# A change to a kernel

A Trainium2 kernel in raw Bass. Each change is traced through the code before it is run; then its result is given, and at the end why.

## The inputs

From the reference program:

~~~python
D_MODEL = 1024
BATCH = 1
SEQ = 1024
DEPTH = 2
CHUNK = 64
Q_BLOCK = 128
HEAD_DIM = 64
EPS = 1e-5
NEG = -1e30
A_HEADS = 4
A_V_DIM = 2 * HEAD_DIM
B_HEADS = 4
B_KV_HEADS = 2
B_GROUP = B_HEADS // B_KV_HEADS
B_WINDOW = 128
B_WIN_CHUNKS = B_WINDOW // CHUNK
C_HEADS = 4
N_ALIBI = A_HEADS + B_HEADS
D_MIX = A_HEADS * A_V_DIM + B_HEADS * HEAD_DIM + C_HEADS * HEAD_DIM
D_FF = 4 * D_MODEL
SPLIT_SIZES = (
    A_HEADS * 2 * HEAD_DIM,
    A_HEADS * 2 * HEAD_DIM,
    A_HEADS * A_V_DIM,
    B_HEADS * HEAD_DIM,
    B_KV_HEADS * HEAD_DIM,
    B_KV_HEADS * HEAD_DIM,
    C_HEADS * HEAD_DIM,
    C_HEADS * HEAD_DIM,
    C_HEADS * HEAD_DIM,
    C_HEADS,
)
D_IN = sum(SPLIT_SIZES)
kernel_name = "hybrid_diff_swa_sink_fox_block"
_drawn_inputs = setup_inputs
def setup_inputs(seed: int = 0) -> dict:
    key = jax.random.key(seed)
    ks = jax.random.split(key, 13)
    nrm = jax.random.normal
    f32 = jnp.float32
    x = nrm(ks[0], (BATCH, SEQ, D_MODEL), f32)
    w_in = nrm(ks[1], (DEPTH, D_MODEL, D_IN), f32) * D_MODEL ** -0.5
    a_lambda = 0.1 * nrm(ks[2], (DEPTH, 4, HEAD_DIM), f32)
    a_subln = 1.0 + 0.02 * nrm(ks[3], (DEPTH, A_V_DIM), f32)
    b_sinks = 0.5 * nrm(ks[4], (DEPTH, B_HEADS), f32)
    c_fbias = 3.0 + 0.5 * nrm(ks[5], (DEPTH, C_HEADS), f32)
    w_out = nrm(ks[6], (DEPTH, D_MIX, D_MODEL), f32) * D_MIX ** -0.5
    g_mix = 1.0 + 0.02 * nrm(ks[7], (DEPTH, D_MODEL), f32)
    g_mlp = 1.0 + 0.02 * nrm(ks[8], (DEPTH, D_MODEL), f32)
    w_up = nrm(ks[9], (DEPTH, D_MODEL, D_FF), f32) * D_MODEL ** -0.5
    w_down = nrm(ks[10], (DEPTH, D_FF, D_MODEL), f32) * D_FF ** -0.5
    g_final = 1.0 + 0.02 * nrm(ks[11], (D_MODEL,), f32)
    return {"x": x, "w_in": w_in, "a_lambda": a_lambda, "a_subln": a_subln, "b_sinks": b_sinks,
            "c_fbias": c_fbias, "w_out": w_out, "g_mix": g_mix, "g_mlp": g_mlp,
            "w_up": w_up, "w_down": w_down, "g_final": g_final}
def setup_inputs(seed=0):
    import zlib
    import numpy as np
    out = dict(_drawn_inputs(seed))
    spreads = {}
    factors = {'a_subln': 4.618, 'b_sinks': 37.517, 'g_final': 23.147, 'c_fbias': 22.976, 'g_mlp': 4.792}
    for name, (base, spread) in spreads.items():
        noise = np.random.default_rng([zlib.crc32(name.encode()), seed]).standard_normal(out[name].shape)
        drawn = base * np.exp(spread * noise) if base else spread * noise
        out[name] = __import__('jax').numpy.asarray(drawn.astype(out[name].dtype))
    for name, factor in factors.items():
        out[name] = (out[name] * factor).astype(out[name].dtype)
    return out
~~~

## The kernel

This version passes the check below. Parts that the changes do not touch are left out, as marked.

~~~python
import math
from contextlib import ExitStack
import numpy as np
import concourse.bass as bass
from concourse import mybir
F32 = mybir.dt.float32
F32R = mybir.dt.float32r
ALU = mybir.AluOpType
ACT = mybir.ActivationFunctionType
AX = mybir.AxisListType
P = 128
BANK = 512
KB = 1024
class Half:
    def __init__(self, index, step, units, slab=None, side=0):
        self.index, self.step, self.units, self.slab, self.side = index, step, units, slab, side
        self.blocks = sum(n for _, _, n in units)
        self.last = False
        self.used = None
        self.frees = 0
class Slot:
    def __init__(self, step, first, half):
        self.step, self.first, self.half = step, first, half
        self.values = None
# ... lines 25 to 30 stand in the diff
def hybrid_encoder(nc, x, w_in, a_lambda, a_subln, b_sinks, c_fbias, w_out, g_mix, g_mlp,
                   w_up, w_down, g_final, out):
    _, S, D = x.shape
    DEPTH = w_in.shape[0]
    HD = a_lambda.shape[2]
# ... lines 36 to 41 left out
    NQ = S // P
    GROUPS = F // D
    assert (S, D, HD, F) == (1024, 1024, 64, 4096) and NC == 8 and NQ == 8 and DEPTH == 2
    OFF_AK = AH * 2 * HD
    OFF_AV = 2 * OFF_AK
    OFF_BQ = OFF_AV + AH * 2 * HD
    OFF_BK = OFF_BQ + BH * HD
    OFF_BV = OFF_BK + BH * HD // 2
    OFF_CQ = OFF_BV + BH * HD // 2
    OFF_CK = OFF_CQ + CH * HD
    OFF_CV = OFF_CK + CH * HD
    OFF_CF = OFF_CV + CH * HD
# ... lines 54 to 56 left out
    ORDER = [("B", 0), ("B", 1), ("C", 0), ("C", 1), ("A", 0), ("A", 1), ("A", 2), ("A", 3)]
    PAIRS = len(ORDER)
# ... lines 59 to 61 left out
    SLOPES = [(SLOPE_B[n], SLOPE_B[2 + n]) if g == "B" else (1.0, 1.0) if g == "C" else (SLOPE_A[n],) * 2
              for g, n in ORDER]
    Q, K, V_ = 0, 1, 2
    SLABS = [None, (0, Q), (0, K), (0, V_), (1, Q), (2, K), (2, Q), (2, V_)]
    for p in range(3, PAIRS):
        SLABS += [(p, Q), (p, K), (p, V_)]
# ... lines 68 to 70 left out
    LATE = 6
# ... lines 72 to 79 left out
    NTURNS = sum(1 for s in SLABS if s and s[1] == V_)
    def slab_of(p, kind):
        return SLABS.index((0 if ORDER[p][0] == "B" and kind != Q else p, kind))
    def q_slot(p):
        return p % 2
    def kv_slot(p):
        return 0 if ORDER[p][0] == "B" else (p + 1) % 2
# ... lines 87 to 89 left out
    def window(t):
        p, i = t // NQ, t % NQ
        blocks = min(i + 1, 2) if ORDER[p][0] == "B" else i + 1
# ... lines 93 to 102 left out
    halves, slots = [], []
    def add_half(step, units, slab=None, side=0):
        halves.append(Half(len(halves), step, units, slab, side))
        return halves[-1]
    for t in range(NT + 1):
        mine = []
        if t:
            grp, b = ORDER[(t - 1) // NQ][0], window(t - 1)[1]
            if grp == "A":
                mine = [add_half(t - 1, [(0, at, min(4, b - at))]) for at in range(0, b, 4)]
            elif 2 * b <= 4:
                mine = [add_half(t - 1, [(0, 0, b), (1, 0, b)])]
            else:
                mine = [add_half(t - 1, [(j, at, min(4, b - at))]) for j in range(2) for at in range(0, b, 4)]
            mine[-1].last = True
        for slab in MIX_AT.get(t, []):
            mine += [add_half(None, [(0, 4 * side, 4)], slab, side) for side in range(2)]
        for k, half in enumerate(mine or [None]):
            slots.append(Slot(t, k == 0, half))
    MIX_LAST = [add_half(None, [(0, 4 * side, 4)], NC - 1, side) for side in range(2)]
    NHALF = len(halves)
    assert NHALF % 2 == 0
    mix_ready = {}
    used = 0
    for h in halves:
        if h.slab is None:
            h.used = used
            used += 1
            same = [o.used + 1 for o in halves[:h.index] if o.slab is None and (o.index - h.index) % 2 == 0]
# ... lines 132 to 134 left out
    NUSED = used
    mix_slot = {s.half.slab: n for n, s in enumerate(slots) if s.half and s.half.slab is not None}
    todo = [(s, c) for s in range(4, IN) for c in range(NC)] + [(OUT + k, c) for k in range(NPARTIAL) for c in range(LATE)]
    held = 0
    for t in range(NT):
        now = [(n, s) for n, s in enumerate(slots) if s.step == t]
        held += PIECES[t // NQ][t % NQ]
        total = held
        for k, (n, s) in enumerate(now):
            if s.turns_v is not None:
                continue
            for _ in range(held - total + -(-total * (k + 1) // len(now))):
                if not todo or (todo[0][0] == OUT and n < mix_slot[todo[0][1]] + 2):
                    break
                s.pieces.append(todo.pop(0))
                held -= 1
                if not todo or todo[0][0] != s.pieces[-1][0]:
                    s.ends = s.pieces[-1][0]
                    if s.ends < IN and SLABS[s.ends][1] == V_:
# ... lines 154 to 159 stand in the diff
    for n, s in enumerate(slots):
# ... lines 161 to 167 stand in the diff
            slots[n + 2 if n2 == EXTRA + 1 else n].split.append(n2)
            if last.ends + 2 == EXTRA - 1:
                extra = slots[n + 3]
        last = s
    extra.split.append(EXTRA)
    for n, s in enumerate(slots):
        if s.ends is not None and s.ends < IN:
            p, kind = SLABS[s.ends]
            if kind == V_:
                assert p < 3 or max(m for m, o in enumerate(slots) if o.values and o.values.step // NQ == p - 2) < n + 1
                assert n + 1 <= min(m for m, o in enumerate(slots) if o.step == NQ * p)
            else:
                assert p < 2 or (p, kind) == (2, K) or s.step >= NQ * (p - 1)
                assert n + 2 <= min(m for m, o in enumerate(slots) if o.step == NQ * p), (n, p, kind)
    for t in range(NT):
        now = [s for s in slots if s.step == t and (s.half is None or s.half.slab is None)]
        wide = phases(t) == 2
        for j in range(2):
            at = (j + 2 if len(now) >= 4 else j) if wide else 0
            now[min(at, len(now) - 1)].exps.append(j)
# ... lines 188 to 193 left out
    x_saved = nc.dram_tensor("x_saved", (P, NC, S), F32, kind="Internal").ap()
    cum_saved = nc.dram_tensor("cum_saved", (DEPTH, CH * S), F32, kind="Internal").ap()
    with ExitStack() as ctx:
        def sem(name):
            return ctx.enter_context(nc.semaphore(name))
        base = (nc.sbuf_base + 31) // 32 * 32
        def place(name, shape, offset, dtype=F32):
            return nc.alloc_sbuf_tensor_at(name, shape, dtype, offset=base + offset)
        W_AT, REGION_AT, PT_AT = 0, (20 * KB, 84 * KB), 148 * KB
        TMP_AT, RMS_AT, GATE_AT, X_AT, T_AT = 156 * KB, 160 * KB, 164 * KB, 168 * KB, 200 * KB
        w_raw = place("w_raw", [P, NC, P], W_AT)
        w_hi = place("w_hi", [P, 2, NC, P], W_AT + 4 * KB, F32R)
        w_lo = place("w_lo", [P, 2, NC, P], W_AT + 12 * KB, F32R)
        wide_hi = [place(f"wide_hi{r}", [P, NC, S], REGION_AT[r], F32R) for r in range(2)]
        wide_lo = [place(f"wide_lo{r}", [P, NC, S], REGION_AT[r] + 32 * KB, F32R) for r in range(2)]
        q_his = [place(f"q_hi{r}", [P, 2, S], REGION_AT[r], F32R) for r in range(2)]
        q_los = [place(f"q_lo{r}", [P, 2, S], REGION_AT[r] + 8 * KB, F32R) for r in range(2)]
        k_his = [place(f"k_hi{r}", [P, 2, S], REGION_AT[r] + 16 * KB, F32R) for r in range(2)]
        k_los = [place(f"k_lo{r}", [P, 2, S], REGION_AT[r] + 24 * KB, F32R) for r in range(2)]
        v_partss = [place(f"v_parts{r}", [P, 2, NQ, 2, P], REGION_AT[r] + 32 * KB, F32R) for r in range(2)]
        probss = [place(f"probs{r}", [P, 4, S], REGION_AT[r] + 48 * KB) for r in range(2)]
        first_rows = place("first_rows", [P, NQ, D], REGION_AT[1])
# ... lines 216 to 223 stand in the diff
        lam_raw = place("lam_raw", [P, DEPTH * 4 * HD], PT_AT + 4 * KB)
        lam_prod_place = place("lam_prod", [P, DEPTH * 2 * HD], PT_AT + 6 * KB)
        sq_sum = place("sq_sum", [P, S], TMP_AT)
        part = place("part", [P, S], TMP_AT)
# ... lines 228 to 233 stand in the diff
        cursor = [T_AT]
        def small(name, shape, dtype=F32):
            t = place(name, shape, cursor[0], dtype)
            cursor[0] += (4 * int(np.prod(shape[1:])) + 31) // 32 * 32
            assert base + cursor[0] <= nc.sbuf_usable_end
            return t
        ident_raw = place("ident_raw", [P, P], PT_AT + 7 * KB)
        ident_r = small("ident_r", [P, P], F32R)
        ident = ident_r[:].bitcast(F32)
# ... lines 243 to 271 left out
        par_raw = place("par_raw", [64, P], TMP_AT)
        ps = [ctx.enter_context(nc.psum_tensor(f"ps{i}", [P, 2 * BANK], F32)) for i in range(4)]
# ... lines 274 to 294 left out
        part_hi = sem("part_hi")
# ... lines 296 to 305 left out
        max_done = sem("max_done")
        exp_done = sem("exp_done")
        combined = sem("combined")
        inv_ready = sem("inv_ready")
        turned = sem("turned")
# ... lines 311 to 316 stand in the diff
        o_var = sem("o_var")
        o_rms = sem("o_rms")
        o_inv_done = sem("o_inv_done")
        o_scaled = sem("o_scaled")
        y_ready = sem("y_ready")
# ... lines 322 to 336 left out
        def at_slab(half):
            return slice(half.side * BANK, (half.side + 1) * BANK)
        @block.sync
        def _(sp):
# ... lines 341 to 358 left out
            for l in range(DEPTH):
                win = w_dram(w_in, l)
                def load_proj(s):
                    if s == 0:
                        return load(l, s, halves_of(win[:, :, D_IN - P:D_IN]))
                    p, kind = SLABS[s]
                    grp, n = ORDER[p]
                    if grp == "B" and kind == Q:
                        at = OFF_BQ + HD * n
                        return load(l, s, [(w_raw[:, :, g * HD:(g + 1) * HD],
                                            win[:, :, at + 2 * HD * g:at + 2 * HD * g + HD]) for g in range(2)])
# ... lines 370 to 373 left out
                if l == 0:
                    sp.dma_start(lam_raw[:], a_lambda.rearrange("(o l) k d -> o (l k d)", o=1).to_broadcast([P, DEPTH * 4 * HD])).then_inc(bc_loaded, 16)
# ... lines 376 to 416 left out
        def _(pool):
# ... lines 418 to 429 left out
            def norm_squares(n):
                for k in range(NC):
# ... lines 432 to 437 left out
                    else:
                        pool.wait_ge(sq_added, NC * n + k)
                        nc.gpsimd.tensor_tensor(sq_sum[:], sq_sum[:], ring[k % 2][:], ALU.add).then_inc(sq_added, 1)
            for l in range(DEPTH):
                def low_weights(n):
                    pool.wait_ge(w_hi_done, LOADS * l + n + 1)
                    j = w_slot(l, load_done(n))
                    nc.gpsimd.tensor_tensor(w_lo[:, j], w_raw[:], w_hi[:, j].bitcast(F32), ALU.subtract).then_inc(w_split, 1)
# ... lines 446 to 459 left out
                nc.gpsimd.tensor_tensor(xw_lo[:].rearrange("p i k n -> p (i k) n"), w_raw[:, 0:2 * NPARTIAL],
                                        xw_hi[:].rearrange("p i k n -> p (i k) n").bitcast(F32),
                                        ALU.subtract).then_inc(w_split, 1)
# ... lines 463 to 467 left out
        def _(act):
            A = nc.scalar
            def split_load(l, n):
                act.wait_ge(w_loaded, 32 * LOADS * l + 32 * n + 32)
                if n == EXTRA:
                    A.activation(xw_hi[:].rearrange("p i k n -> p (i k) n"), w_raw[:, 0:2 * NPARTIAL],
                                 ACT.Copy).then_inc(w_hi_done, 1)
# ... lines 475 to 478 left out
                A.activation(w_hi[:, w_slot(l, d)], w_raw[:], ACT.Copy).then_inc(w_hi_done, 1)
            def prepare(n, k, c, h_hi, gain, square=True):
                A.activation(h_hi[:, c], xt[:, c], ACT.Copy,
# ... lines 482 to 488 left out
            def root_mean_square(n):
                act.wait_ge(ss_done, n + 1)
                A.activation(rms_col[:], ps[2][:, 0:NQ], ACT.Sqrt, bias=eps[:, 0:1], scale=1.0 / D).then_inc(rms_done, 1)
            def rms_to_rows(n):
                act.wait_ge(rms_spread, n + 1)
                A.activation(inv_rms[:], ps[2][:], ACT.Copy).then_inc(rms_out, 1)
# ... lines 495 to 502 left out
            for c in range(NC):
                act.wait_ge(x_ready, c + 1)
                A.activation(wide_hi[0][:, c], xt[:, c], ACT.Copy, scale=param[:, c:c + 1]).then_inc(h_hi_done, 1)
# ... lines 506 to 508 left out
                if c >= NC // 2:
                    for b in range(2):
                        first_squares(2 * (c - NC // 2) + b)
            act.drain()
            A.activation(rms_col[:], row_sq[:], ACT.Sqrt, bias=eps[:, 0:1], scale=1.0 / D).then_inc(rms_done, 1)
# ... lines 514 to 523 stand in the diff
                    act.wait_ge(evacuated, EVACS * l + s + 1)
                    dst = q_hi[:, q_slot(p)] if kind == Q else k_hi[:, kv_slot(p)]
                    A.activation(dst, part[:], ACT.Copy).then_inc(part_hi, 1)
                if l:
                    root_mean_square(2 * l - 1)
# ... lines 529 to 550 left out
                def exponentials(t, j):
                    p, i = t // NQ, t % NQ
                    grp, n = ORDER[p]
                    width, at = window(t)[1] * P, (2 * t + j) % 8
                    act.wait_ge(max_done, NT * l + t + 1)
                    total = a_sum[:, n * NQ + i:n * NQ + i + 1] if grp == "A" and j == 0 else row_sum[:, at:at + 1]
                    sl = slope[:, 2 * p + j:2 * p + j + 1]
                    e = A.activation(probs[:, (2 * t + j) % 4, 0:width], probs[:, (2 * t + j) % 4, 0:width], ACT.Exp,
                                     bias=neg_max[:, at:at + 1], scale=sl, accum_out=total)
                    if grp == "B":
                        e = A.activation(sink_exp[:, at:at + 1], sink[:, 4 * l + 2 * p + j:4 * l + 2 * p + j + 1], ACT.Exp,
                                         bias=neg_max[:, at:at + 1], scale=sl)
                    e.then_inc(exp_done, 1)
                def half_high(half):
                    act.wait_ge(turned, NHALF * l + half.index + 1)
                    bank = bank_of(l, half)
                    src = ps[2][:, BANK * bank:BANK * bank + half.blocks * P]
                    if half.slab is not None:
                        c = chunk_of(half.slab)
                        A.activation(wide_hi[here][:, half.slab, at_slab(half)], src, ACT.Copy,
                                     scale=mix_gain[:, NC * l + c:NC * l + c + 1]).then_inc(pt_hi_done, 1)
                        return
                    if NUSED * l + half.frees:
                        act.wait_ge(pt_used, NUSED * l + half.frees)
                    A.activation(pt_hi[:, bank, 0:half.blocks], src.rearrange("p (b q) -> p b q", q=P),
                                 ACT.Copy).then_inc(pt_hi_done, 1)
                def finish_o(t):
                    p, i = t // NQ, t % NQ
                    grp, n = ORDER[p]
                    act.wait_ge(o_summed, NT * l + t + 1)
                    if grp == "A":
                        if NQ * (AH * l + n) + i:
                            act.wait_ge(o_squared, NQ * (AH * l + n) + i)
                        A.activation(o_junk[:], o_out[:, p, i * P:(i + 1) * P], ACT.Square,
                                     accum_out=o_sq[:, n * NQ + i:n * NQ + i + 1]).then_inc(o_squared, 1)
                        return
                    act.wait_ge(inv_ready, NQ * FIRST_A * l + t + 1)
                    for j in range(2):
                        at = i * P + (HD * n if grp == "B" else HD * j)
                        o = o_out[:, j if grp == "B" else p, at:at + HD]
                        e = A.activation(o, o, ACT.Copy, scale=inv_sum[:, (2 * t + j) % 8:(2 * t + j) % 8 + 1])
                    e.then_inc(o_normed, 1)
# ... lines 593 to 595 left out
                for s in slots:
                    if s.ended is not None and s.ended < IN:
                        part_high(s.ended)
                    ahead = s.half and s.half.slab is None and s.step % NQ >= 4
                    if ahead:
# ... lines 601 to 608 stand in the diff
                        split_load(l, n)
                    if s.step in SCALE_AT and s.first:
                        rms_of_heads(*SCALE_AT[s.step])
                if slots[-1].summed is not None:
                    finish_o(slots[-1].summed)
                finish_o(NT - 1)
# ... lines 615 to 617 left out
                h_hi = wide_hi[there]
# ... lines 619 to 626 left out
                def next_weights(k, j):
                    act.wait_ge(w_loaded, 32 * (LOADS * l + FFN_LOAD + 2) + 32 * k + 32)
                    act.wait_ge(slab_done, DONE * l + FFN_DONE + 1 + k)
                    A.activation(w_hi[:, w_slot(l, FFN_DONE + j)], w_raw[:], ACT.Copy).then_inc(w_hi_done, 1)
                def hidden(g, m, j):
# ... lines 632 to 634 left out
                    A.activation(u_hi[:, 2 * m + j], ring[j][:], ACT.Copy).then_inc(relu_sq, 1)
# ... lines 636 to 648 left out
                for k in range(NC):
                    act.wait_ge(evacuated, EVACS * l + FFN_EVAC + 16 * (GROUPS - 1) + NC + k + 1)
                    if l + 1 < DEPTH:
                        prepare(2 * l + 1, k, k, wide_hi[there], 2 * NC * (l + 1) + k)
                        spill(k)
                    elif k:
# ... lines 655 to 663 left out
            for c in range(NC):
# ... lines 665 to 668 left out
                A.activation(turn_in[c % 2][:], xt[:, c], ACT.Copy,
                             scale=param[:, 2 * DEPTH * NC + c:2 * DEPTH * NC + c + 1]).then_inc(y_ready, 1)
        @block.vector
        def _(dve):
# ... lines 673 to 675 left out
            for q, (s_lo, s_hi) in enumerate(SLOPES):
                for j, s in enumerate((s_lo, s_hi)):
                    V.memset(slope[:, 2 * q + j:2 * q + j + 1], s)
                    V.memset(neg_slope[:, 2 * q + j:2 * q + j + 1], -s)
                    V.memset(q_scale[j * HD:(j + 1) * HD, q:q + 1], HD ** -0.5 / s)
# ... lines 681 to 690 left out
            V.tensor_copy(param[:], ps[1][:, 0:64])
# ... lines 692 to 695 left out
            def split_load(l, n):
                dve.wait_ge(w_hi_done, LOADS * l + n + 1)
                j = w_slot(l, load_done(n))
                V.tensor_tensor(w_lo[:, j], w_raw[:], w_hi[:, j].bitcast(F32), ALU.subtract).then_inc(w_split, 1)
            def h_low(count, hi, lo, c, gain):
                dve.wait_ge(h_hi_done, count)
                V.scalar_tensor_tensor(out=lo[:, c], in0=xt[:, c], scalar=param[:, gain:gain + 1],
                                       in1=hi[:, c].bitcast(F32), op0=ALU.mult, op1=ALU.subtract).then_inc(h_split, 1)
# ... lines 704 to 706 left out
            for c in range(NC):
                dve.wait_ge(x_turned, c + 1)
                V.tensor_copy(xt[:, c], ps[2 + c % 2][:]).then_inc(x_ready, 1)
                if c:
                    h_low(c, wide_hi[0], wide_lo[0], c - 1, c - 1)
                if c in (1, 4):
                    split_load(0, c // 4)
            h_low(NC, wide_hi[0], wide_lo[0], NC - 1, NC - 1)
# ... lines 715 to 721 stand in the diff
                        dve.wait_ge(split_done, NSPLIT * l + s - 1)
                    p, kind = SLABS[s]
                    src = ps[s % 2 if s < 4 else 1]
                    if kind == Q:
                        e = V.scalar_tensor_tensor(out=part[:], in0=src[:], scalar=q_scale[:, p:p + 1], in1=inv_rms[:],
                                                   op0=ALU.mult, op1=ALU.mult)
                    else:
                        e = V.tensor_tensor(part[:], src[:], inv_rms[:], ALU.mult)
                    e.then_inc(evacuated, 1)
# ... lines 731 to 737 stand in the diff
                        e = V.tensor_tensor(q_lo[:, q_slot(p)], part[:], q_hi[:, q_slot(p)].bitcast(F32), ALU.subtract)
                    else:
                        e = V.tensor_tensor(k_lo[:, kv_slot(p)], part[:], k_hi[:, kv_slot(p)].bitcast(F32), ALU.subtract)
                    e.then_inc(split_done, 1)
# ... lines 742 to 744 left out
                V.tensor_tensor(cum[96:P], ps[0][96:P], inv_rms[96:P], ALU.mult).then_inc(evacuated, 1)
# ... lines 746 to 749 left out
                V.tensor_scalar(g_in, g_in, param[96:P, NPAR + DEPTH + l:NPAR + DEPTH + l + 1], 0.0, ALU.add, ALU.min)
                V.drain()
                V.tensor_tensor(g_tmp, g_tmp, g_in, ALU.subtract)
                V.drain()
                V.tensor_tensor_scan(g_in, ones[96:P, 0:1].to_broadcast([32, S]), g_tmp, 0.0, ALU.mult, ALU.add)\
# ... lines 755 to 759 left out
                if l == 0:
                    dve.wait_ge(bc_loaded, 32)
                    lam4 = lam_raw[:].rearrange("p (a k d) -> p a k d", k=2, d=HD)
                    lam_prod = lam_prod_place[:].rearrange("p (a d) -> p a d", d=HD)
                    V.tensor_tensor(lam_prod, lam4[:, :, 0], lam4[:, :, 1], ALU.mult)
                    V.drain()
                    V.tensor_reduce(lam_dot[:], lam_prod, AX.X, ALU.add).then_inc(setup_dve, 1)
                    for n in range(DEPTH):
                        for p in range(2):
                            for j in range(2):
                                at = 4 * n + 2 * p + j
                                h = 2 * j + p
                                V.tensor_scalar(sink[:, at:at + 1], sink_raw[:, n * BH + h:n * BH + h + 1], 1.0 / SLOPE_B[h],
# ... lines 773 to 779 left out
                def lambdas():
                    dve.wait_ge(setup_act, 1)
                    for n in range(DEPTH):
                        lam_init = 0.8 - 0.6 * math.exp(-0.3 * n)
                        V.tensor_tensor(neg_lam[:, n:n + 1], lam_dot[:, 2 * n + 1:2 * n + 2], lam_dot[:, 2 * n:2 * n + 1],
                                        ALU.subtract)
                        V.drain()
                        V.tensor_scalar(neg_lam[:, n:n + 1], neg_lam[:, n:n + 1], -lam_init, None, ALU.add)
                    V.drain()
                def biased_max(t, ph):
                    p, i = t // NQ, t % NQ
                    grp, n = ORDER[p]
                    k0, blocks = window(t)
# ... lines 793 to 803 left out
                    for j in range(2):
                        if grp == "A":
                            bias = far[:, S - width + key0:S - width + key1]
                        elif grp == "B":
# ... lines 808 to 810 left out
                        e = V.tensor_tensor_reduce(out=probs[:, (2 * t + j) % 4, key0:key1],
                                                   in0=ps[0][:, BANK * j:BANK * j + key1 - key0], in1=bias, scale=1.0,
                                                   scalar=row_max[:, a + j:a + j + 1] if ph else -3e38,
                                                   op0=ALU.add, op1=ALU.max, accum_out=to[:, a + j:a + j + 1])
# ... lines 815 to 819 left out
                    if grp == "B":
                        for j in range(2):
                            at = 4 * l + 2 * p + j
                            e = V.tensor_scalar(neg_max[:, a + j:a + j + 1], row_max[:, a + j:a + j + 1], sink[:, at:at + 1],
# ... lines 824 to 827 left out
                def combine(t):
                    p, i = t // NQ, t % NQ
                    n = ORDER[p][1]
# ... lines 831 to 837 left out
                    V.scalar_tensor_tensor(out=probs[:, (2 * t) % 4, 0:width], in0=probs[:, (2 * t + 1) % 4, 0:width],
                                           scalar=lam_ratio[:, c:c + 1], in1=probs[:, (2 * t) % 4, 0:width],
                                           op0=ALU.mult, op1=ALU.add).then_inc(combined, 1)
                def invert_sums(t):
                    c = (2 * t) % 8
                    dve.wait_ge(exp_done, 2 * NT * l + 2 * t + 2)
                    if ORDER[t // NQ][0] == "B":
                        V.tensor_tensor(row_sum[:, c:c + 2], row_sum[:, c:c + 2], sink_exp[:, c:c + 2], ALU.add)
                        V.drain()
                    V.reciprocal(inv_sum[:, c:c + 2], row_sum[:, c:c + 2]).then_inc(inv_ready, 1)
                def half_low(half):
                    dve.wait_ge(pt_hi_done, NHALF * l + half.index + 1)
                    bank = bank_of(l, half)
                    src = ps[2][:, BANK * bank:BANK * bank + half.blocks * P]
                    if half.slab is not None:
                        c = chunk_of(half.slab)
                        V.scalar_tensor_tensor(out=wide_lo[here][:, half.slab, at_slab(half)], in0=src,
                                               scalar=mix_gain[:, NC * l + c:NC * l + c + 1],
                                               in1=wide_hi[here][:, half.slab, at_slab(half)].bitcast(F32),
                                               op0=ALU.mult, op1=ALU.subtract).then_inc(pt_split, 1)
# ... lines 858 to 863 stand in the diff
                    dve.wait_ge(pt_used, NUSED * l + max(h.used + 1 for h in halves if h.step == t))
                    at = BANK * (t % 2)
                    if grp == "A":
                        V.tensor_reduce(o_out[:, p, i * P:(i + 1) * P],
# ... lines 868 to 873 stand in the diff
                    else:
                        dst = o_out[:, p, i * P:(i + 1) * P].rearrange("p (m e) -> p m e", e=HD)
                    V.tensor_reduce(dst, both, AX.X, ALU.add).then_inc(o_summed, 1)
                def variances(n0, n1):
                    dve.wait_ge(o_squared, NQ * AH * l + NQ * n1)
# ... lines 879 to 882 left out
                    V.scalar_tensor_tensor(out=o_inv[:, h], in0=o_sq[:, h], scalar=1.0 / P, in1=o_inv[:, h],
                                           op0=ALU.mult, op1=ALU.add).then_inc(o_var, 1)
# ... lines 885 to 887 left out
                def add_out(k):
                    dve.wait_ge(x_back[k], 16 * (l + 1))
                    dve.wait_ge(slab_done, DONE * l + OUT + k + 1)
                    V.tensor_tensor(xt[:, k], ps[1][:], xt[:, k], ALU.add).then_inc(evacuated, 1)
                dve.wait_ge(x_spilled, 16 * NC * (l + 1))
                for s in slots:
                    t = s.step
# ... lines 895 to 898 left out
                    if s.first and t:
                        if ORDER[(t - 1) // NQ][0] == "A":
# ... lines 901 to 903 left out
                    if s.turns_v is not None:
# ... lines 905 to 907 left out
                    if s.ended is not None and s.ended < IN and s.turns_v is None:
                        part_low(s.ended)
                    if s.ends is not None:
                        if s.ends < IN:
                            evacuate(s.ends)
                        else:
# ... lines 914 to 921 stand in the diff
                        variances(*SCALE_AT[t])
                    if t - 1 in SCALE_AT and s.first:
                        invert_heads(*SCALE_AT[t - 1])
                sum_values(NT - 1)
                variances(3, 4)
# ... lines 927 to 933 left out
                h_hi, h_lo = wide_hi[there], wide_lo[there]
                lasts = 0
                for f, c in enumerate(OFIN):
# ... lines 937 to 942 left out
                    V.tensor_tensor(xt[:, c], ps[FINAL_OUT_PS[f]][:], xt[:, c], ALU.add).then_inc(evacuated, 1)
# ... lines 944 to 949 left out
                def next_weights(k, j):
                    dve.wait_ge(w_hi_done, LOADS * l + FFN_LOAD + 3 + k)
                    z = w_slot(l, FFN_DONE + j)
                    V.tensor_tensor(w_lo[:, z], w_raw[:], w_hi[:, z].bitcast(F32), ALU.subtract).then_inc(w_split, 1)
                def hidden(g, m, j):
                    dve.wait_ge(slab_done, DONE * l + FFN_DONE + 16 * g + 2 * m + (j + 1))
                    V.scalar_tensor_tensor(out=ring[j][:], in0=ps[j][:], scalar=0.0, in1=inv_rms[:], op0=ALU.max,
                                           op1=ALU.mult).then_inc(evacuated, 1)
                    dve.wait_ge(relu_sq, GROUPS * NC * l + NC * g + 2 * m + (j + 1))
                    V.tensor_tensor(u_lo[:, 2 * m + j], ring[j][:], u_hi[:, 2 * m + j].bitcast(F32),
                                    ALU.subtract).then_inc(u_split, 1)
# ... lines 961 to 967 left out
                with dve.Fori(0, GROUPS - 1) as g:
                    up(g)
                    with dve.Fori(0, NC // 2) as m:
                        for j in range(2):
                            dve.wait_ge(slab_done, DONE * l + FFN_DONE + 16 * g + 2 * m + (NC + j + 1))
                            V.tensor_tensor(xt[:, 2 * m + j], ps[j][:], xt[:, 2 * m + j], ALU.add).then_inc(evacuated, 1)
                            next_weights(16 * g + 2 * m + (NC + j), j)
                up(GROUPS - 1)
                for k in range(NC):
                    dve.wait_ge(slab_done, DONE * l + FFN_DONE + 16 * (GROUPS - 1) + NC + k + 1)
                    V.tensor_tensor(xt[:, k], ps[k % 2][:], xt[:, k], ALU.add).then_inc(evacuated, 1)
                    if k < NC - 2:
                        split_load(l, FFN_LOAD + 16 * (GROUPS - 1) + NC + k + 2)
                    elif l + 1 < DEPTH:
                        split_load(l + 1, k - (NC - 2))
                    if l + 1 < DEPTH:
                        h_low(2 * NC * (l + 1) + k + 1, wide_hi[there], wide_lo[there], k, 2 * NC * (l + 1) + k)
            invert_rms(2 * DEPTH)
            V.drain()
            for c in range(NC):
                dve.wait_ge(y_turned, c + 1)
                V.tensor_tensor(rows[:, :, c * P:(c + 1) * P], ps[FINAL_PS[c % 3]][:].rearrange("p (b d) -> p b d", d=P),
                                rms_col[:].unsqueeze(2).to_broadcast([P, NQ, P]), ALU.mult).then_inc(rows_done, 1)
        @block.tensor
        def _(pe):
            T = nc.tensor
            def turn(src, dst, count, done):
                for b in range(count):
                    tr = T.transpose(dst[:, b * P:(b + 1) * P], src[:, b * P:(b + 1) * P], ident)
                tr.then_inc(done, 1)
            def sum_squares(n):
                pe.wait_ge(sq_added, NC * n + NC)
                for b in range(NQ):
                    mm = T.matmul(ps[2][:, b:b + 1], sq_sum[:, b * P:(b + 1) * P], ones[:], start=True, stop=True)
                mm.then_inc(ss_done, 1)
            def spread_rms(n):
                pe.wait_ge(rms_inverted, n + 1)
                for b in range(NQ):
                    mm = T.matmul(ps[2][:, b * P:(b + 1) * P], rms_col[:, b:b + 1].to_broadcast([P, P]), ident,
                                  start=True, stop=True)
                mm.then_inc(rms_spread, 1)
            def accumulate(p, w0, w1, h0, h1, start, stop):
                for n, (w, h) in enumerate(((w0, h0), (w0, h1), (w1, h0))):
                    for t in range(S // BANK):
                        mm = T.matmul(ps[p][:, bass.ts(t, BANK)], w, h[:, bass.ts(t, BANK)],
                                      start=(start and n == 0), stop=(stop and n == 2))
                return mm
            pe.wait_ge(setup_pool, 6)
            pe.wait_ge(par_loaded, 16 * (2 * DEPTH + 3))
            T.transpose(ps[1][:, 0:64], par_raw[:], ident_raw[0:64, 0:64]).then_inc(setup_pe, 1)
            def turn_x(c):
# ... lines 1019 to 1021 left out
                    pe.wait_ge(x_ready, c - 1)
                for b in range(NQ):
                    tr = T.transpose(ps[2 + c % 2][:, b * P:(b + 1) * P], first_rows[:, b, c * P:(c + 1) * P], ident_raw[:])
                tr.then_inc(x_turned, 1)
            for l in range(DEPTH):
# ... lines 1027 to 1033 stand in the diff
                    if c == NC - 1:
                        mm.then_inc(slab_done, 1)
                def project(s):
                    pe.wait_ge(w_split, LOADS * l + s + 1)
                    if EVACS * l + s > 1:
# ... lines 1039 to 1068 left out
                def scores(t, ph):
                    p, i = t // NQ, t % NQ
                    grp = ORDER[p][0]
                    k0, blocks = window(t)
                    key0, key1 = BANK * ph, min(blocks * P, BANK * (ph + 1))
# ... lines 1074 to 1077 left out
                    masked = grp == "C" and key1 == blocks * P
                    for n, (q, k) in enumerate(((q_hi, k_hi), (q_hi, k_lo), (q_lo, k_hi))):
                        for j in range(2):
                            half = slice(j * HD, (j + 1) * HD)
                            mm = T.matmul(ps[0][:, BANK * j:BANK * j + key1 - key0], q[half, q_slot(p), i * P:(i + 1) * P],
                                          k[half, kv_slot(p), k0 * P + key0:k0 * P + key1],
                                          start=(n == 0), stop=(n == 2 and not masked))
                    if masked:
                        for j in range(2):
                            mm = T.matmul(ps[0][:, BANK * j + key1 - key0 - P:BANK * j + key1 - key0], ident_r[:], causal[:],
                                          start=False, stop=True)
                    mm.then_inc(scored, 1)
                def dense(pieces):
                    for s, c in pieces:
                        if s < IN:
                            if c == 0:
                                pe.wait_ge(w_split, LOADS * l + s + 1)
                                if SLABS[s - 1][1] == V_ and s > 4:
# ... lines 1096 to 1109 left out
                        mm = accumulate(1, w_hi[:, j, chunk_of(c)], w_lo[:, j, chunk_of(c)], wide_hi[here][:, c],
                                        wide_lo[here][:, c], c == 0, c == LATE - 1)
                        if c == LATE - 1:
                            mm.then_inc(slab_done, 1)
                def turn_half(half):
                    if NHALF * l + half.index > 1:
                        pe.wait_ge(pt_split, NHALF * l + half.index - 1)
                    bank = bank_of(l, half)
                    if half.slab is not None:
# ... lines 1119 to 1123 left out
                    elif ORDER[half.step // NQ][0] == "A":
                        pe.wait_ge(combined, NQ * AH * l + half.step - NQ * FIRST_A + 1)
                    at = BANK * bank
                    for j, b0, n in half.units:
                        if half.slab is None:
                            src = probs[:, (2 * half.step + j) % 4]
                            if ORDER[half.step // NQ][0] != "A":
                                pe.wait_ge(exp_done, 2 * NT * l + 2 * half.step + j + 1)
                        for b in range(b0, b0 + n):
                            tr = T.transpose(ps[2][:, at:at + P], src[:, b * P:(b + 1) * P], ident)
                            at += P
                    tr.then_inc(turned, 1)
                def values(half):
                    t = half.step
                    p, i = t // NQ, t % NQ
                    grp = ORDER[p][0]
                    k0, blocks = window(t)
                    pe.wait_ge(pt_split, NHALF * l + half.index + 1)
                    if i == 0:
                        pe.wait_ge(split_done, NSPLIT * l + slab_of(p, V_))
                    if half.units[0][:2] == (0, 0) and NT * l + t >= 2:
# ... lines 1145 to 1150 stand in the diff
                        for b in range(b0, b0 + n):
                            T.matmul(o.rearrange("p (h e) -> p h e", h=2), pt_hi[:, bank, at],
                                     v_parts[:, kv_slot(p), k0 + b, :, e], start=(b == 0), stop=False)
                            mm = T.matmul(o[:, 0:w], pt_lo[:, bank, at], v_parts[:, kv_slot(p), k0 + b, 0, e],
# ... lines 1155 to 1160 stand in the diff
                                      wide_lo[here][:, slab], start, stop)
                for s in slots:
                    t = s.step
                    early = max(min(2, len(s.pieces)), len(s.pieces) - 1)
                    if s.first and t < NT:
                        scores(t, 0)
                    if s is slots[0]:
                        pe.wait_ge(evacuated, EVACS * l + 4)
                        turn(part, ps[3], NQ, v_turned)
                    if s.turns_v is not None:
                        pe.wait_ge(evacuated, EVACS * l + slab_of(s.turns_v, V_) + 1)
                        turn(part, ps[1], NQ, v_turned)
                    dense(s.pieces[:early])
# ... lines 1174 to 1179 stand in the diff
                            pe.wait_ge(w_split, LOADS * l + EXTRA + 2)
                        for slab in (0, 1) if s.first else (2, 3):
                            out_piece(4, slab, 0, slab == 0, False)
                    if s.half:
                        turn_half(s.half)
# ... lines 1185 to 1202 left out
                for f, k in enumerate(OFIN):
# ... lines 1204 to 1210 left out
                    if k < NPARTIAL:
                        for i in range(2):
                            mm = accumulate(p, xw_hi[:, i, k], xw_lo[:, i, k], wide_hi[here][:, LATE + i],
                                            wide_lo[here][:, LATE + i], i == 0, i == 1)
                        mm.then_inc(last_done, 1)
                        continue
                    pe.wait_ge(w_split, LOADS * l + OUT + k + 2)
                    for slab in range(NC):
                        mm = out_piece(k, slab, p, slab == 0, slab == NC - 1)
                    mm.then_inc(slab_done, 1)
                f_hi, f_lo = wide_hi[there], wide_lo[there]
                u_hi, u_lo = wide_hi[here], wide_lo[here]
                def up(g, m, j, between=None):
# ... lines 1224 to 1227 left out
                    for n, c in enumerate(OFIN):
# ... lines 1229 to 1232 left out
                        mm = accumulate(j, w_hi[:, z, c], w_lo[:, z, c], f_hi[:, c], f_lo[:, c], n == 0, n == NC - 1)
                    mm.then_inc(slab_done, 1)
                def down(g, m, j):
# ... lines 1236 to 1240 left out
                    for c in range(NC):
                        if c == NC - 1:
                            pe.wait_ge(u_split, GROUPS * NC * l + NC * g + NC)
                        mm = accumulate(j, w_hi[:, z, c], w_lo[:, z, c], u_hi[:, c], u_lo[:, c], c == 0, c == NC - 1)
                    mm.then_inc(slab_done, 1)
# ... lines 1246 to 1269 left out
def kernel(**inputs):
# ... lines 1271 to 1274 left out
    for name in _INS:
        a = np.ascontiguousarray(inputs[name])
        arrays[f"in_{name}_dram"] = a
        args.append(nc.dram_tensor(f"in_{name}_dram", a.shape, mybir.dt.from_np(a.dtype), kind="ExternalInput").ap())
    shape = inputs["x"].shape
    args.append(nc.dram_tensor("out_0_dram", shape, F32, kind="ExternalOutput").ap())
# ... lines 1281 to 1283 left out
~~~

## The check

Each version is built for the chip and then run in the instruction-level simulator with its race detector on. The run must end, and the outputs must be finite and agree with the reference within bounds. A version can fail by a data race, a semaphore race, a deadlock, NaN or inf, wrong values, a read of memory that it has not written, or a refusal by the build. The simulator fills memory that was never written with NaN and refuses most reads of bytes that still belong to an earlier tile.

## Change 1, to the kernel above

~~~diff
--- before.py
+++ after.py
@@ -25,6 +25,7 @@
         self.pieces, self.ends, self.ended, self.split = [], None, None, []
         self.turns_v = None
         self.summed = None
+        self.unfold = None
         self.stored = None
         self.exps = []
         self.second = False
@@ -154,6 +155,8 @@
                         slots[n + 1].turns_v = SLABS[s.ends][0]
                     break
     assert not todo and not held, (todo, held)
+    def folds(t):
+        return ORDER[t // NQ][0] == "C"
     def load_of(done):
         return done if done < EXTRA else done + 1
     last = None
@@ -161,7 +164,12 @@
         s.values = last.half if last and last.half and last.half.slab is None else None
         if s.values and s.values.last:
             s.summed = s.values.step
-        s.stored = last.summed if last else None
+        s.unfold = last.summed if last and last.summed is not None and folds(last.summed) else None
+        s.stored = []
+        if last and last.unfold is not None:
+            s.stored.append(last.unfold)
+        if last and last.summed is not None and not folds(last.summed):
+            s.stored.append(last.summed)
         if last and last.ends is not None:
             s.ended = last.ends
             n2 = load_of(last.ends + 2)
@@ -216,8 +224,10 @@
         first_sq = place("first_sq", [P, NQ, S], REGION_AT[1] + 32 * KB)
         rows = place("rows", [P, NQ, D], REGION_AT[0])
         turn_in = [place(f"turn_in{i}", [P, S], REGION_AT[0] + (48 + 4 * i) * KB) for i in range(2)]
+        c_partss = [place(f"c_parts{r}", [P, 2, NQ, 2, 2, HD], REGION_AT[r] + 32 * KB, F32R) for r in range(2)]
         pt_hi = place("pt_hi", [P, 2, 4, P], PT_AT, F32R)
         pt_lo = place("pt_lo", [P, 2, 4, P], PT_AT + 4 * KB, F32R)
+        pt_both = place("pt_both", [P, 2, 2, 4, P], PT_AT, F32R)
         ring = [place("ring0", [P, S], PT_AT), place("ring1", [P, S], PT_AT + 4 * KB)]
         gate_tmp = place("gate_tmp", [P, S], PT_AT)
         causal_raw = place("causal_raw", [P, P], PT_AT)
@@ -228,6 +238,7 @@
         xw_hi = place("xw_hi", [P, 2, NPARTIAL, P], RMS_AT, F32R)
         inv_rms = place("inv_rms", [P, S], RMS_AT)
         cum = place("cum", [P, S], GATE_AT)
+        fold = place("fold", [P, 2 * P], GATE_AT)
         xw_lo = place("xw_lo", [P, 2, NPARTIAL, P], GATE_AT, F32R)
         o_out = place("o_out", [P, PAIRS, S], X_AT)
         xt = place("xt", [P, NC, S], X_AT)
@@ -311,6 +322,8 @@
         pt_hi_done = sem("pt_hi_done")
         pt_split = sem("pt_split")
         pt_used = sem("pt_used")
+        folded = sem("folded")
+        unfolded = sem("unfolded")
         o_summed = sem("o_summed")
         o_normed = sem("o_normed")
         o_squared = sem("o_squared")
@@ -514,10 +527,15 @@
             for l in range(DEPTH):
                 here, there = l % 2, (l + 1) % 2
                 q_hi, k_hi, v_parts, probs = q_his[there], k_his[there], v_partss[there], probss[there]
+                c_parts = c_partss[there]
                 def part_high(s):
                     p, kind = SLABS[s]
                     if kind == V_:
                         act.wait_ge(v_turned, NTURNS * l + sum(1 for z in SLABS[1:s + 1] if z[1] == V_))
+                        if ORDER[p][0] == "C":
+                            A.activation(c_parts[:, kv_slot(p), :, :, 0], ps[1][:].rearrange("p (b m e) -> p b m e", m=2, e=HD),
+                                         ACT.Copy).then_inc(part_hi, 1)
+                            return
                         A.activation(v_parts[:, kv_slot(p), :, 0], ps[3 if s == 3 else 1][:].rearrange("p (b d) -> p b d", d=P),
                                      ACT.Copy).then_inc(part_hi, 1)
                         return
@@ -601,8 +619,8 @@
                         half_high(s.half)
                     for j in s.exps:
                         exponentials(s.step, j)
-                    if s.stored is not None:
-                        finish_o(s.stored)
+                    for t in s.stored:
+                        finish_o(t)
                     if s.half and not ahead:
                         half_high(s.half)
                     for n in s.split:
@@ -715,7 +733,7 @@
             for l in range(DEPTH):
                 here, there = l % 2, (l + 1) % 2
                 q_hi, q_lo, k_hi, k_lo = q_his[there], q_los[there], k_his[there], k_los[there]
-                v_parts, probs = v_partss[there], probss[there]
+                v_parts, c_parts, probs = v_partss[there], c_partss[there], probss[there]
                 def evacuate(s):
                     dve.wait_ge(slab_done, DONE * l + s + 1)
                     if s > 1:
@@ -731,7 +749,10 @@
                 def part_low(s):
                     p, kind = SLABS[s]
                     dve.wait_ge(part_hi, NSPLIT * l + s)
-                    if kind == V_:
+                    if kind == V_ and ORDER[p][0] == "C":
+                        e = V.tensor_tensor(c_parts[:, kv_slot(p), :, :, 1], ps[1][:].rearrange("p (b m e) -> p b m e", m=2, e=HD),
+                                            c_parts[:, kv_slot(p), :, :, 0].bitcast(F32), ALU.subtract)
+                    elif kind == V_:
                         e = V.tensor_tensor(v_parts[:, kv_slot(p), :, 1], ps[3 if s == 3 else 1][:].rearrange("p (b d) -> p b d", d=P),
                                             v_parts[:, kv_slot(p), :, 0].bitcast(F32), ALU.subtract)
                     elif kind == Q:
@@ -858,6 +879,11 @@
                         return
                     V.tensor_tensor(pt_lo[:, bank, 0:half.blocks], src.rearrange("p (b q) -> p b q", q=P),
                                     pt_hi[:, bank, 0:half.blocks].bitcast(F32), ALU.subtract).then_inc(pt_split, 1)
+                def fold_values(t):
+                    dve.wait_ge(pt_used, NUSED * l + max(h.used + 1 for h in halves if h.step == t))
+                    at = BANK * (t % 2)
+                    V.tensor_reduce(fold[:], ps[3][:, at:at + 4 * P].rearrange("p (m h q) -> p m q h", m=2, h=2), AX.X,
+                                    ALU.add).then_inc(folded, 1)
                 def sum_values(t):
                     p, i = t // NQ, t % NQ
                     grp, n = ORDER[p]
@@ -868,6 +894,8 @@
                                         ps[3][:, at:at + 2 * P].rearrange("p (h e) -> p e h", h=2), AX.X,
                                         ALU.add).then_inc(o_summed, 1)
                         return
+                    if grp == "C":
+                        dve.wait_ge(unfolded, 2 * NQ * l + t - 2 * NQ + 1)
                     both = ps[3][:, at:at + 4 * HD].rearrange("p (m h e) -> p m e h", h=2, e=HD)
                     if grp == "B":
                         dst = o_out[:, 0:2, i * P + HD * n:i * P + HD * n + HD]
@@ -914,8 +942,13 @@
                             add_out(s.ends - OUT)
                     if s.half:
                         half_low(s.half)
+                    if s.unfold is not None:
+                        sum_values(s.unfold)
                     if s.summed is not None:
-                        sum_values(s.summed)
+                        if folds(s.summed):
+                            fold_values(s.summed)
+                        else:
+                            sum_values(s.summed)
                     if l == 0 and t == NQ and s.first:
                         lambdas()
                     if t in SCALE_AT and s.first:
@@ -1027,7 +1060,7 @@
                 here, there = l % 2, (l + 1) % 2
                 h_hi, h_lo = wide_hi[here], wide_lo[here]
                 q_hi, q_lo, k_hi, k_lo = q_his[there], q_los[there], k_his[there], k_los[there]
-                v_parts, probs = v_partss[there], probss[there]
+                v_parts, c_parts, probs = v_partss[there], c_partss[there], probss[there]
                 def piece(s, c, p):
                     j = w_slot(l, s)
                     mm = accumulate(p, w_hi[:, j, c], w_lo[:, j, c], h_hi[:, c], h_lo[:, c], c == 0, c == NC - 1)
@@ -1145,6 +1178,16 @@
                         pe.wait_ge(o_summed, NT * l + t - 1)
                     bank, at = bank_of(l, half), 0
                     w = P if grp == "A" else HD
+                    if grp == "C":
+                        for j, b0, n in half.units:
+                            o = ps[3][:, BANK * (t % 2) + 2 * P * j:BANK * (t % 2) + 2 * P * (j + 1)]
+                            for b in range(b0, b0 + n):
+                                mm = T.matmul(o.rearrange("p (h q) -> p h q", h=2),
+                                              c_parts[:, kv_slot(p), k0 + b, j].rearrange("p h e -> p (h e)"), pt_both[:, :, bank, at],
+                                              start=(b == 0), stop=(b == blocks - 1))
+                                at += 1
+                        mm.then_inc(pt_used, 1)
+                        return
                     for j, b0, n in half.units:
                         o = ps[3][:, BANK * (t % 2) + 2 * w * j:BANK * (t % 2) + 2 * w * (j + 1)]
                         e = slice(0, P) if grp == "A" else slice(j * HD, (j + 1) * HD)
@@ -1155,6 +1198,12 @@
                                           start=False, stop=(b == blocks - 1))
                             at += 1
                     mm.then_inc(pt_used, 1)
+                def turn_values(t):
+                    pe.wait_ge(folded, 2 * NQ * l + t - 2 * NQ + 1)
+                    at = BANK * (t % 2)
+                    for j in range(2):
+                        tr = T.transpose(ps[3][:, at + P * j:at + P * (j + 1)], fold[:, j * P:(j + 1) * P], ident)
+                    tr.then_inc(unfolded, 1)
                 def out_piece(k, slab, p, start, stop):
                     j = w_slot(l, OUT + k)
                     return accumulate(p, w_hi[:, j, chunk_of(slab)], w_lo[:, j, chunk_of(slab)], wide_hi[here][:, slab],
@@ -1174,6 +1223,8 @@
                     if s.second:
                         scores(t, 1)
                     dense(s.pieces[early:])
+                    if s.unfold is not None:
+                        turn_values(s.unfold)
                     if t == NT:
                         if s.first:
                             pe.wait_ge(scores_read, NPHASE * (l + 1))
~~~

### Trace

1. The hunks in order.
- `Slot`: new field `unfold`.
- `folds(t)`: true for group "C", pairs 2 and 3, steps 16 to 31.
- Slot loop: `unfold` comes one slot after `summed` for C steps; `stored` becomes a list.
- `c_parts` [P,2,NQ,2,2,HD] F32R over `v_parts`; `pt_both` [P,2,2,4,P] F32R over `pt_hi` and `pt_lo`.
- `fold` [P,256] F32 at `GATE_AT`, shared with `cum` and `xw_lo`.
- Semaphores `folded`, `unfolded`.
- ScalarE `part_high`: C values go from `ps[1]` to `c_parts[..., 0]`; `finish_o` runs over the list.
- VectorE: `part_low` writes `c_parts[..., 1]`; new `fold_values`; `sum_values` waits on `unfolded`; the slot loop calls both.
- TensorE: C branch of `values` into `ps[3]`; new `turn_values`, called after `dense`.

2. Layouts. `c_parts` holds 2·8·2·2·64·4 = 16 KiB, the size of `v_parts` (2·8·2·128·4), ending at 48 KiB where `probs` starts. `pt_both[:, 0]` covers `PT_AT` to +4 KiB, which is `pt_hi`; `pt_both[:, 1]` is `pt_lo`. So `pt_both[:, :, bank, at]` is [P,2,128] with hi and lo of one block. The stationary `c_parts[:, slot, k0+b, j]` is (h,e), contiguous, 128 columns. The output `o` is [128 (h,e), (h',q)], 256 fp32 columns at `512·(t%2) + 256·j`, so both heads fill exactly one bank. `pt_both` is only ever read under that name, the writes being under `pt_hi` and `pt_lo`. Both writes precede the read through `pe.wait_ge(pt_split, NHALF * l + half.index + 1)`, since `half_low` first waits on `pt_hi_done`. Both writers output F32R, as the matmul operand is. The kernel has no tile pools, and the bytes are written before the read.

3. Arithmetic. `fold_values` views the bank as "p (m h q) -> p m q h" and sums over h', giving `fold`[(h,e), (m,q)]. `turn_values` transposes head j to columns `at+128j`, giving [q, (h,e)]. `both` reads `at:at + 4 * HD` as (m h e) and sums h. The result is (v_hi+v_lo)(p_hi+p_lo) per head, in the order `dst` expects. The values agree with the old path, with the lo·lo term added.

4. Accumulation bits. For t=16 (b=1) and t=17 (b=2) one half holds units j=0 then j=1. For t=23 (b=8) the halves are (0,0,4), (0,4,4), (1,0,4), (1,4,4). Head 0 always ends before `start=(b == 0)` of head 1. The Trainium skill, "PSUM — Partial Sum Buffer", states that the first matmul of a group clears bits over the bank but not data, so head 0's finished sum survives. The transposes come after `fold_values` has read both heads.

5. Semaphore counts. `folded` and `unfolded` each rise once per C step, 16 per layer. The wait `2 * NQ * l + t - 2 * NQ + 1` gives 1 for l=0, t=16; 8 for t=23; 16 for t=31; 17 for l=1, t=16. Each semaphore has one incrementing engine, and `unfolded` sits on the last transpose, a matmul that completes in program order.

6. Can the engines wait in a cycle? Let n be the slot where `summed` = t. VectorE folds in slot n; TensorE runs `turn_values(t)` in n+1 before `turn_half`; VectorE runs `half_low` then `sum_values(t)` in n+1; ScalarE runs `finish_o(t)` in n+2. `values(t+2)` waits `o_summed >= t+1` with `NT * l + t - 1` taken at t+2; it follows all halves of t+1, so it lies in slot n+2 or later. `summed` for t+1 is no earlier than n+1, and there `sum_values(s.unfold)` precedes it. Thus `o_summed` still rises in step order: 15 (B) then 16; 31 then 32 (A). At that last boundary `stored` lists 31 before 32. No cycle shows in the printed lines; 895 to 907 and 1185 to 1202 are left out.

7. PSUM ordering in `ps[3]`. Matmuls → `pt_used` → `fold_values` → `folded` → transposes → `unfolded` → `sum_values` → `o_summed` → `values(t+2)`. Step t+1 uses the other bank. Every pair on one bank is chained by a semaphore.

8. Reuse of `fold` between steps. `turn_values(16)` reads `fold`; `fold_values(17)` writes it again. VectorE reaches that write only after `sum_values(16)`, which holds `dve.wait_ge(unfolded, 1)`. That wait closes the write-after-read for every step to 31.

9. Is `cum` still live when `fold` overwrites it? `fold` covers the first 1 KiB of `GATE_AT` on all 128 partitions, columns 0 to 255 of `cum`. `cum[96:P]` receives the forget gate and the scan `tensor_tensor_scan(g_in, ...)`. A DRAM tensor `cum_saved` of (DEPTH, CH·S) exists, so the sums leave SBUF at some point. The C bias in `biased_max` is in lines 808 to 810, left out, as are the DMAs on `cum_saved`. The printed uses of `cum` all come before the slot loop. No printed line reads `cum` in steps 16 to 31, but where the C bias sits cannot be settled from the printed lines. `inv_rms` at `RMS_AT` is read by `evacuate` throughout those steps, `part` holds `TMP_AT`, and `far` is the bias for A. The region at `GATE_AT` is 4 KiB, one [P,S] tensor. If a C bias of width S is read from `cum`, then `fold_values(16)` replaces keys 0 to 255, and steps 19 onward read attention values as bias.

10. `xw_lo` shares the bytes too. GpSimd writes it after load `EXTRA`, in slot `extra`, three slots after the slab with `last.ends + 2 == EXTRA - 1`. The output slabs need `mix_slot` of slabs up to `LATE`, which include A pairs, and `xw_hi` overwrites `inv_rms`, which must outlive the last `evacuate` (pair 7). That write therefore follows step 31 by many steps. The value of `EXTRA` and the waits in 446 to 459 are left out.

11. Slots of `c_parts`. `kv_slot` is 1 for p=2 and 0 for p=3, as before, the same bytes and the same `part_hi` and `split_done` counts. C slabs are s=7 and s=10, so `ps[1]` is the right source. The high and low writes now interleave in 256-byte runs, and the low write waits `part_hi`. The read `pe.wait_ge(split_done, ...)` at i=0 orders both before the matmul. VectorE's subtract takes one PSUM input only. The new early `return` in `values` drops no wait, as all waits precede it.

12. Weighing. The new chain is closed in steps 5 to 8, the arithmetic in step 3. The riskiest access closed by a printed line is the rewrite of `fold`, closed by `dve.wait_ge(unfolded, 2 * NQ * l + t - 2 * NQ + 1)`. The open place is the overlap of `fold` with `cum` in step 9, which would give wrong values or a race, and rests wholly on unprinted lines. On the printed lines alone no fault follows, so the forecast is a pass, with that overlap as a large remaining risk.

Verdict before the run: it passes the check (chance of passing: 50 in 100).

### Result

The version read memory that it had not written, or went out of bounds.

~~~text
RuntimeError: Attempt to read data for sbuf tensor pt_both_77 (id: 34) accessed memory that's potentially conflicting with
  - pt_hi_75 (line 209, 
~~~

## Trying a fix

The message refuses a read under the name `pt_both` (its `id: 34`) because the bytes are held by `pt_hi`. The `line 209` belongs to the `pt_hi` entry, and the list is cut there. Change 1 placed `pt_both` as a tensor of its own at `PT_AT`, over `pt_hi` and `pt_lo`. `half_high` writes `pt_hi`, `half_low` writes `pt_lo`, and the C branch of `values` then reads `pt_both[:, :, bank, at]`, a name that nothing ever writes. The waits order the accesses, but the bytes still belong to the written tensors. The repair must give writer and reader one tensor while keeping the joint hi and lo operand. Making `pt_hi` and `pt_lo` views of `pt_both` does so at the declaration alone. `c_parts` and `fold` are each written and read under their own names.

~~~diff
--- before.py
+++ after.py
@@ -226,7 +226,6 @@
         turn_in = [place(f"turn_in{i}", [P, S], REGION_AT[0] + (48 + 4 * i) * KB) for i in range(2)]
         c_partss = [place(f"c_parts{r}", [P, 2, NQ, 2, 2, HD], REGION_AT[r] + 32 * KB, F32R) for r in range(2)]
-        pt_hi = place("pt_hi", [P, 2, 4, P], PT_AT, F32R)
-        pt_lo = place("pt_lo", [P, 2, 4, P], PT_AT + 4 * KB, F32R)
         pt_both = place("pt_both", [P, 2, 2, 4, P], PT_AT, F32R)
+        pt_hi, pt_lo = pt_both[:, 0], pt_both[:, 1]
         ring = [place("ring0", [P, S], PT_AT), place("ring1", [P, S], PT_AT + 4 * KB)]
         gate_tmp = place("gate_tmp", [P, S], PT_AT)
~~~

The views cover the same bytes as before: index 0 is 4 KiB at `PT_AT` and index 1 the next 4 KiB. The printed uses index and slice them, which a view allows. Every write and read then names one tensor, so this refusal should go. Hidden faults remain possible: the interleaved `c_parts` reads over old `v_parts` bytes, and a left-out reader of `cum` after `fold` overwrites it. The first seems unlikely, the second is the larger doubt. Chance of passing: 77 in 100.

The patched version passed the check.

The run confirms that the refusal came from reading under a name that nothing writes; it was in the simulator, and the patched version was not run on a chip. The patch only quiets the check: addresses, data, instructions and waits stay as change 1 had them. It gives up no overlap of the engines and no part of the change. The printed code shows no other place to mend.

## Why change 1 failed

The deciding rule comes from the check: the simulator refuses most reads of bytes that still belong to another tensor, whatever semaphore orders the accesses. Before change 1, `values` read `pt_hi[:, bank, at]` and `pt_lo[:, bank, at]` under the writers' names.

By the code only the checker objects: the offsets match, and `pe.wait_ge(pt_split, NHALF * l + half.index + 1)` follows both writes; a chip was not run.

The trace in hindsight. Step 2 held the fault and closed it. It noted that `pt_both` is read under one name and written under two others, then ended "The kernel has no tile pools, and the bytes are written before the read." It took ownership of bytes to be tracked only for pool tiles, and ordering to be enough. The run applied the rule to `place` tensors. The contrast was printed: `c_parts` got its own writers in `part_high` and `part_low`, `pt_both` got none.

Step 12 therefore ranked wrongly, naming the rewrite of `fold` and its overlap with `cum`. Its sentence "On the printed lines alone no fault follows" is false: the printed declarations, writers and reader, with the stated check, were enough to find the refused read. The patched version leaves `fold` at `GATE_AT` and passes in the simulator, so step 9's suspicion was not a fault there. Step 10 is one slot short: the slab ends in `last`, slot n − 1, and `extra = slots[n + 3]` is four slots after it, not three; this has no bearing on the fault.

To carry over. When a change places a new SBUF tensor over the bytes of existing ones to get a joint view, find, for the bytes of each read under the new name, a write under that name that comes after the last write under the old names. If there is none, the simulator refuses most such reads even with correct semaphores, whereas slices of one tensor are not refused on this ground.
